# A change to a kernel

A Trainium2 kernel in raw Bass. Each change is traced through the code before it is run; then its result is given, and at the end why.

## The inputs

From the reference program:

~~~python
D_MODEL = 1024
BATCH = 1
SEQ = 1024
DEPTH = 1
GRID_W = 64
CTX_LEN = 256
A_HEADS = 4
A_DQK = 128
A_DV = 256
A_QK_WIDTH = A_HEADS * A_DQK
A_WIDTH = A_HEADS * A_DV
MLSTM_CHUNK = 128
SHORT_CONV_W = 5
B_GROUPS = 4
B_WIDTH = 1024
B_CHUNK = 128
ROWS_PER_CHUNK = B_CHUNK // GRID_W
D_FF = -(-(8 * D_MODEL) // (3 * 256)) * 256
N_MOD = 6
EPS = 1e-6
IN_SIZES = (A_QK_WIDTH, A_QK_WIDTH, A_WIDTH, A_WIDTH, 4 * A_HEADS, B_WIDTH, B_WIDTH, D_MODEL, D_MODEL)
IN_WIDTH = sum(IN_SIZES)
IN_SPLITS = tuple(int(s) for s in np.cumsum(IN_SIZES)[:-1])
kernel_name = 'hybrid_mlstm_gmlp_diffusion_block'
_drawn_inputs = setup_inputs
def setup_inputs(seed: int = 0) -> dict:
    key = jax.random.key(seed)
    ks = jax.random.split(key, 24)
    L, D = DEPTH, D_MODEL
    def nrm(k, shape, scale):
        return jax.random.normal(k, shape, jnp.float32) * scale
    gate_i = nrm(ks[11], (L, 2, A_HEADS), 0.1)
    gate_f = jnp.linspace(3.0, 6.0, A_HEADS, dtype=jnp.float32) + nrm(ks[12], (L, 2, A_HEADS), 0.1)
    gate_b = jnp.stack([gate_i, gate_f], axis=2).reshape(L, 4 * A_HEADS)
    return {
        'x': nrm(ks[0], (BATCH, SEQ, D), 1.0),
        'c': nrm(ks[1], (BATCH, D), 1.0),
        'ctx': nrm(ks[2], (BATCH, CTX_LEN, D), 1.0),
        'c_ctx': nrm(ks[3], (D,), 1.0),
        'w_ada': nrm(ks[4], (L, D, N_MOD * D), 0.5 * D ** -0.5),
        'b_ada': nrm(ks[5], (L, N_MOD * D), 0.02),
        'norm1_g': 1.0 + nrm(ks[6], (L, D), 0.1),
        'norm2_g': 1.0 + nrm(ks[7], (L, D), 0.1),
        'w_in': nrm(ks[8], (L, D, IN_WIDTH), D ** -0.5),
        'conv_w': nrm(ks[9], (L, SHORT_CONV_W, 2 * A_QK_WIDTH), SHORT_CONV_W ** -0.5),
        'conv_b': nrm(ks[10], (L, 2 * A_QK_WIDTH), 0.02),
        'gate_b': gate_b,
        'head_g': 1.0 + nrm(ks[13], (L, A_HEADS, A_DV), 0.1),
        'vnorm_g': 1.0 + nrm(ks[14], (L, B_WIDTH), 0.1),
        'w_spatial': nrm(ks[15], (L, B_GROUPS, B_CHUNK, B_CHUNK), 0.5 * B_CHUNK ** -0.5),
        'b_spatial': 1.0 + nrm(ks[16], (L, B_GROUPS, B_CHUNK), 0.1),
        'w_pa': nrm(ks[17], (L, A_WIDTH, D), A_WIDTH ** -0.5),
        'w_pb': nrm(ks[18], (L, B_WIDTH, D), B_WIDTH ** -0.5),
        'w_out': nrm(ks[19], (L, D, D), D ** -0.5),
        'w_ff1': nrm(ks[20], (L, D, D_FF), D ** -0.5),
        'w_ff3': nrm(ks[21], (L, D, D_FF), D ** -0.5),
        'w_ff2': nrm(ks[22], (L, D_FF, D), D_FF ** -0.5),
        'final_g': 1.0 + nrm(ks[23], (D,), 0.1),
    }
def setup_inputs(seed=0):
    import zlib
    import numpy as np
    out = dict(_drawn_inputs(seed))
    spreads = {}
    factors = {'ctx': 6.6,
     'c_ctx': 3.809,
     'b_ada': 2.676,
     'norm1_g': 3.007,
     'conv_b': 64.0,
     'head_g': 5.695,
     'vnorm_g': 8.0,
     'b_spatial': 4.552,
     'norm2_g': 4.788}
    for name, (base, spread) in spreads.items():
        noise = np.random.default_rng([zlib.crc32(name.encode()), seed]).standard_normal(out[name].shape)
        drawn = base * np.exp(spread * noise) if base else spread * noise
        out[name] = __import__('jax').numpy.asarray(drawn.astype(out[name].dtype))
    for name, factor in factors.items():
        out[name] = (out[name] * factor).astype(out[name].dtype)
    return out
~~~

## The kernel

This version passes the check below. Parts that the changes do not touch are left out, as marked.

~~~python
from contextlib import ExitStack
import concourse.bass as bass
from concourse import mybir
F32 = mybir.dt.float32
F32R = mybir.dt.float32r
I32 = mybir.dt.int32
ALU = mybir.AluOpType
ACT = mybir.ActivationFunctionType
AX = mybir.AxisListType.X
ds = bass.ds
P = 128
D = 1024
KT = D // P
NLAT, NCTX = 1024, 256
LT, CT = NLAT // P, NCTX // P
TT = LT + CT
HALF = 512
HEADS, DQK, DV = 4, 128, 256
L = 128
DFF = 2816
CW = 256
# ... lines 22 to 27 stand in the diff
DVA = DV + 2
QSCALE = 0.25 * DQK ** -0.5
N_H, N_V, N_U, N_PB, N_PA, N_O, N_F = 0, 12, 16, 20, 28, 36, 40
T_H, T_V, T_U, T_PB, T_PA, T_O, T_X, T_F = 0, 40, 56, 64, 80, 96, 112, 120
HT = 10
FT = 12
A, B, C = 0, 1, 2
LINKS_H, LINKS_U, LINKS_O = 76, 4, 8
MAGIC = float(0x5F3759DF)
def tile_of(direction, j):
    if direction == 0:
        return j
    return CT - 1 - j if j < CT else TT + CT - 1 - j
class Chain:
    def __init__(self, eng, semaphore):
        self.eng, self.sem, self.base, self.i, self.per, self.n = eng, semaphore, 0, 0, 0, 0
    def link(self, instruction):
        self.n += 1
        instruction.then_inc(self.sem, 1)
        self.eng.wait_ge(self.sem, self.i * self.per + (self.base + self.n))
    def enter(self, i, per):
        self.base, self.n, self.i, self.per = self.base + self.n, 0, i, per
    def leave(self, passes):
        assert self.n == self.per, (self.n, self.per)
        self.base, self.n, self.i, self.per = self.base + passes * self.per, 0, 0, 0
def build(nc, x, c, ctx, c_ctx, w_ada, b_ada, norm1_g, norm2_g, w_in, conv_w, conv_b, gate_b, head_g,
# ... lines 54 to 57 left out
    ada_v, win_v = rows_first(w_ada), rows_first(w_in)
# ... lines 59 to 62 left out
    with es:
        def sb(name, shape, dt=F32, stack=es):
            return stack.enter_context(nc.sbuf_tensor(name, shape, dt))
        def sem(name):
# ... lines 67 to 72 stand in the diff
        mod = sb("mod", [P, 6, KT])
# ... lines 74 to 82 stand in the diff
            ada_raw = [sb(f"ada_raw{k}", [P, 2 * D], stack=tmp) for k in range(4)]
        whi = [sb(f"whi{k}", [P, 8 * CW], F32R) for k in range(2)]
        wlo = [sb(f"wlo{k}", [P, 8 * CW], F32R) for k in range(2)]
        with ExitStack() as sH:
            ctx_hi = sb("ctx_hi", [P, KT, NCTX], F32R, sH)
            ctx_lo = sb("ctx_lo", [P, KT, NCTX], F32R, sH)
# ... lines 89 to 97 stand in the diff
                nM = sb("nM", [8, NLAT], stack=s1)
                nMr = sb("nMr", [8, NLAT], stack=s1)
                hc = sb("hc", [P, 5, 2, TT], stack=s1)
# ... lines 101 to 108 left out
                WB = sb("WB", [P, 2, NLAT], stack=s1)
                ktok = sb("ktok", [P, TT, DQK], stack=s1)
                vaug = sb("vaug", [P, TT, DVA], stack=s1)
# ... lines 112 to 125 stand in the diff
                    mpv = sb("mpv", [8, TT + 1], stack=s2)
                    dg8 = sb("dg8", [8, 2, 8, TT], stack=s2)
                    zer = sb("zer", [8, L], stack=s2)
                    ones8 = sb("ones8", [8, P], stack=s2)
# ... lines 130 to 172 left out
        PD = [es.enter_context(nc.psum_tensor(f"PD{s}", [P, 2 * HALF], F32)) for s in range(2)]
        PM = es.enter_context(nc.psum_tensor("PM", [P, 4 * HALF], F32))
        consts = sem("consts")
        vec_in = sem("vec_in")
        gate_in = sem("gate_in")
# ... lines 178 to 183 left out
        slot_free = [sem(f"slot_free{s}") for s in range(2)]
        dve_own = sem("dve_own")
        act_own = sem("act_own")
        pool_own = sem("pool_own")
        vecT = sem("vecT")
# ... lines 189 to 194 stand in the diff
        ada_mm = sem("ada_mm")
        adarow_ready = sem("adarow_ready")
        adacol_done = sem("adacol_done")
# ... lines 198 to 210 stand in the diff
        g5_ready = sem("g5_ready")
        head_cols = sem("head_cols")
        conv_done = sem("conv_done")
# ... lines 214 to 245 left out
        sv_done = sem("sv_done")
        y_f32 = sem("y_f32")
        y_hi_d = sem("y_hi_d")
        yb_ready = sem("yb_ready")
# ... lines 250 to 252 left out
        sg_used = sem("sg_used")
# ... lines 254 to 270 left out
        def _(sp):
            for t in range(TT):
                src = ctx_t[:, t, :] if t < CT else x_t[:, t - CT, :]
# ... lines 274 to 278 left out
            def load(n, *sources):
                for half in range(2):
                    for view, col, width in sources:
                        sp.lower_ap_dma(view[:, 4 * half:4 * half + 4, ds(col, width)])
                    sp.wait_ge(w_ready[half], n + 1)
                    at = 0
                    for view, col, width in sources:
                        dst = raw[half][:, :].rearrange("p (k n) -> p k n", k=4)[:, :, at:at + width]
                        sp.dma_start(dst, view[:, 4 * half:4 * half + 4, ds(col, width)])\
                            .then_inc(raw_in[half], 16)
                        at += width
            def load_rows(n, block_no):
                for half in range(2):
                    sp.lower_ap_dma(f2_v[:, ds(block_no * 2 + half, 1), :])
                    sp.wait_ge(w_ready[half], n + 1)
                    dst = raw[half][:, :].rearrange("p (o n) -> p o n", o=1)
                    sp.dma_start(dst, f2_v[:, ds(block_no * 2 + half, 1), :]).then_inc(raw_in[half], 16)
# ... lines 296 to 304 left out
            load_qk(0)
            with sp.Fori(0, HEADS - 1) as h:
                load_vo(h)
# ... lines 308 to 314 stand in the diff
            with sp.Fori(0, 4) as i:
                load(i + N_U, (win_v, i * CW + CU, CW))
            with sp.Fori(0, 4) as i:
                load(i * 2 + N_PB, (win_v, i * CW + CGB, CW))
# ... lines 319 to 331 left out
            last = NFB - 2
# ... lines 333 to 340 left out
        def _(pool):
            own = Chain(pool, pool_own)
            own.link(nc.gpsimd.memset(ident[:, :], 0.0))
# ... lines 344 to 363 stand in the diff
                                        base=0, pattern=[[sign, L]], channel_multiplier=-sign)\
                    .then_inc(consts, 1)
            for pad in (slice(0, PAD), slice(PAD + NLAT, 2 * PAD + NLAT)):
                nc.gpsimd.memset(work[:, :, pad], 0.0).then_inc(consts, 1)
            for pad in (slice(0, PAD), slice(PAD + NCTX, 2 * PAD + NCTX)):
                nc.gpsimd.memset(kcraw[:, pad], 0.0).then_inc(consts, 1)
            nc.gpsimd.memset(vaug[:, :, DV:DVA], 1.0).then_inc(consts, 1)
# ... lines 371 to 381 left out
            pool.wait_ge(spill, 16 * HEADS + 1)
# ... lines 383 to 400 left out
            pool.dma_start(fg[:, :], final_g.rearrange("(o n) -> o n", o=1).to_broadcast([P, D]))\
                .then_inc(fg_in, 16)
# ... lines 403 to 408 stand in the diff
            act.dma_start(rows1[80:88, :], conv_b.rearrange("o (k p) -> (o k) p", p=P)).then_inc(vec_in, 16)
            act.dma_start(rows1[88:128, :], conv_w.rearrange("o m (k p) -> (o m k) p", p=P)).then_inc(vec_in, 16)
            act.dma_start(rows2[0:8, :], head_g.rearrange("o h (k p) -> (o h k) p", p=P)).then_inc(vec_in, 16)
            act.dma_start(rows2[8:16, :], vnorm_g.rearrange("o (k p) -> (o k) p", p=P)).then_inc(vec_in, 16)
            def split_hi(raw_at, buf, free=None):
                if free is not None:
                    act.wait_ge(tile_done, free)
                for half in range(2):
                    act.wait_ge(raw_in[half], raw_at)
# ... lines 418 to 424 stand in the diff
                act.wait_ge(x_in[t], 16)
                own.link(nc.scalar.activation(xnT[:, 0, 0:D], xtok[:, t, :], ACT.Square,
                                              accum_out=rs[:, 0, t:t + 1]))
            for t in range(0, TT, 2):
                act.wait_ge(xT_done, t + 1)
# ... lines 430 to 457 stand in the diff
                act.wait_ge(tile_done, T + 2)
                nc.scalar.activation(work[:, 1, PAD:PAD + NLAT], PD[1][:, :], ACT.Copy).then_inc(slot_free[1], 1)
                act.wait_ge(tile_done, T + 3)
                nc.scalar.activation(kcraw[:, PAD:PAD + NCTX], PD[0][:, 0:NCTX], ACT.Copy)\
                    .then_inc(slot_free[0], 1)
                act.wait_ge(conv_done, h * 3 + 1)
                nc.scalar.activation(WB[:, 0, :], qT[:, :], ACT.Tanh, scale=0.5).then_inc(th_done, 1)
                def v_out(n):
                    s = (3 + n) % 2
                    act.wait_ge(tile_done, T + (4 + n))
                    nc.scalar.activation(vaug[:, 2 * n:2 * n + 2, 0:DV],
                                         PD[s][:, :].rearrange("p (t n) -> p t n", t=2)[:, :, 0:DV],
                                         ACT.Copy).then_inc(slot_free[s], 1)
                act.wait_ge(conv_done, h * 3 + 2)
                nc.scalar.activation(WB[:, 1, :], kT[:, NCTX:], ACT.Tanh, scale=0.5).then_inc(th_done, 1)
                v_out(0)
                act.wait_ge(conv_done, h * 3 + 3)
                nc.scalar.activation(junkH[:, :], kT[:, 0:NCTX], ACT.Tanh, scale=0.5).then_inc(th_done, 1)
# ... lines 476 to 479 left out
                for d in range(2):
                    act.wait_ge(nm_ready, h * 2 + (d + 1))
                    for t in range(LT):
                        at = d * NLAT + t * L
                        i = nc.scalar.activation(WB[:, d, t * L:(t + 1) * L], PM[:, at:at + L], ACT.Exp,
                                                 bias=hc[:, 3, d, CT + t:CT + t + 1])
# ... lines 486 to 489 left out
                for d in range(2):
                    for t in range(LT):
                        at = PAD + t * L
                        i = nc.scalar.activation(work[:, d, at:at + L], work[:, d, at:at + L], ACT.Exp,
                                                 bias=hc[:, 0, d, CT + t:CT + t + 1])
                i.then_inc(d_ready, 1)
                for m in range(2):
                    act.wait_ge(spill, h * 16 + 1)
                    act.wait_ge(tile_done, T + (9 + m))
                    nc.scalar.activation(sgo[:, m, :], PD[m][:, :], ACT.Tanh, scale=0.5).then_inc(slot_free[m], 1)
# ... lines 500 to 512 stand in the diff
                    if cc == 0:
                        split_next(i * 2 + (N_V + 1), B, i * 8 + T_V)
                    else:
                        split_next(i * 2 + (N_V + 2), A, i * 8 + (T_V + 4))
                    for p in range(4):
                        act.wait_ge(tile_done, i * 8 + (T_V + 4 * cc + p + 1))
# ... lines 519 to 526 left out
            nc.scalar.activation(wsp_hi[:, :, :], PM[:, HALF:2 * HALF].rearrange("p (g t) -> p g t", g=4),
                                 ACT.Copy).then_inc(wsp_hi_d, 1)
# ... lines 529 to 613 left out
            for t in range(LT):
                act.wait_ge(slot_free[t % 2], (T_F + 4 + FT * (NFB - 1) + t) // 2 + 2)
                own.link(nc.scalar.activation(junkF[:, :], xs[:, t, :], ACT.Square, accum_out=rs[:, 0, t:t + 1]))
        @block.vector
# ... lines 618 to 625 stand in the diff
                for _ in range(3):
                    own.link(v.tensor_tensor(t, y, y, ALU.mult))
                    own.link(v.tensor_tensor(t, t, a, ALU.mult))
                    own.link(v.tensor_scalar(t, t, -0.5, 1.5, ALU.mult, ALU.add))
                    own.link(v.tensor_tensor(y, y, t, ALU.mult))
            def split_lo(n, buf):
                for half in range(2):
                    at = slice(half * 4 * CW, (half + 1) * 4 * CW)
                    dve.wait_ge(hi_done, n * 2 + (half + 1))
                    v.tensor_tensor(wlo[buf][:, at], raw[half][:, :], whi[buf][:, at].bitcast(F32),
                                    ALU.subtract).then_inc(w_ready[half], 1)
            dve.wait_ge(vecT, 1)
            own.link(v.tensor_copy(cols2[:, :], PM[:, P:P + 16]))
            v.tensor_copy(cols[:, :], PM[:, 0:P]).then_inc(cols_ready, 1)
            dve.wait_ge(cth_ready, 1)
            dve.wait_ge(cols_ready, 1)
            flat = csil[:, :, :].rearrange("p s k -> p (s k)")
# ... lines 643 to 653 stand in the diff
                    .then_inc(xT_read[1], 1)
            dve.wait_ge(ada_mm, KT)
            v.tensor_copy(xtok[0:2, 0:2, :].rearrange("p a b -> p (a b)"), PM[0:2, :]).then_inc(adarow_ready, 1)
            dve.wait_ge(adacol_done, 1)
# ... lines 658 to 708 stand in the diff
                at = slice(j * L, (j + 1) * L)
                own.link(v.tensor_tensor_scan(mrow[:, at], urow[:, at], urow[:, at], mpv[:, j:j + 1],
                                              ALU.max, ALU.max))
                end = slice((j + 1) * L - 1, (j + 1) * L)
# ... lines 713 to 722 left out
            v.tensor_copy(mrow[:, NCTX:], brow[:, TT * P - 1:NCTX - 1:-1]).then_inc(row_ready, 1)
# ... lines 724 to 726 left out
            for k, g in ((0, 4), (1, 3)):
                on_all = PM[:, 160 + 80 * k:240 + 80 * k].rearrange("p (r j) -> p r j", j=TT)
                v.tensor_copy(G5[:, g, 0:4, :], on_all[:, 0:4, :])
                v.tensor_copy(G5[:, g, 4:8, 0:CT], on_all[:, 4:8, CT - 1::-1])
                i = v.tensor_copy(G5[:, g, 4:8, CT:], on_all[:, 4:8, TT - 1:CT - 1:-1])
                i.then_inc(pm_free, 1)
            dve.wait_ge(pm_free, 2)
# ... lines 734 to 740 stand in the diff
                              G5[:, :, :, :].rearrange("p g (d h) t -> p g d (h t)", d=2)[:, :, :, ds(h * TT, TT)])
                taps = cols[:, 80:128].rearrange("p (m t) -> p m t", t=8)
                v.tensor_copy(cwh[:, 0, :].unsqueeze(2), taps[:, :, ds(h, 1)])
                v.tensor_copy(cwh[:, 1, :].unsqueeze(2), taps[:, :, ds(h + HEADS, 1)])
                v.tensor_scalar(hgh[:, :], cols2[:, ds(h * 2, 2)], 0.5, None, ALU.mult)
                for d in range(2):
# ... lines 747 to 753 stand in the diff
                    for m in range(1, TAPS):
                        i = v.scalar_tensor_tensor(out=dst, in0=src[:, m:m + width],
                                                   scalar=cwh[:, which, m + 1:m + 2], in1=dst,
                                                   op0=ALU.mult, op1=ALU.add)
# ... lines 758 to 774 left out
                v.scalar_tensor_tensor(out=kT[:, 0:NCTX], in0=junkH[:, :], scalar=1.0, in1=kT[:, 0:NCTX],
                                       op0=ALU.add, op1=ALU.mult).then_inc(qk_ready, 1)
# ... lines 777 to 788 left out
                dve.wait_ge(s_done, h + 1)
                dve.wait_ge(d_ready, h + 1)
# ... lines 791 to 796 stand in the diff
                            continue
                        bank = PM[:, (2 + d) * HALF:(2 + d) * HALF + DVA - 1]
# ... lines 799 to 801 left out
                        else:
                            dve.wait_ge(c_ready, h * 18 + (2 * j + d - 1))
                            t = tile_of(d, j)
                            v.scalar_tensor_tensor(out=Cst[:, d, (j + 1) % 2, 0:DVA - 1],
                                                   in0=Cst[:, d, j % 2, 0:DVA - 1], scalar=hc[:, 4, d, t:t + 1],
                                                   in1=bank, op0=ALU.mult, op1=ALU.add).then_inc(c_ready, 1)
                    if j < CT:
                        continue
                    for d in range(2):
# ... lines 811 to 813 left out
                        dve.wait_ge(num_done, h * 16 + (2 * (j - CT) + d + 1))
# ... lines 815 to 818 left out
                        first = (j - CT < LT // 2)
# ... lines 820 to 826 left out
                dve.wait_ge(act_own, h * LT + (TT + 1 + LT))
# ... lines 828 to 832 left out
                for m in range(2):
                    dve.wait_ge(sgo_ready, h * 2 + (m + 1))
# ... lines 835 to 841 stand in the diff
                    q = i * 2 + cc
                    for k in range(KT):
# ... lines 844 to 847 left out
                        else:
                            dve.wait_ge(ada2_used, q * KT + (k + 2))
                            v.scalar_tensor_tensor(out=Tacc[:, :], in0=ada2[k % 2][:, :],
                                                   scalar=csil[:, 0, k:k + 1], in1=Tacc[:, :],
                                                   op0=ALU.mult, op1=ALU.add).then_inc(ada2_used, 1)
                    dve.wait_ge(T_mm, q + 1)
                    v.tensor_tensor(mod[:, ds(q + 2, 1), :], PM[:, 0:KT].rearrange("p (o k) -> p o k", o=1),
                                    cols[:, ds(q * KT + 48, KT)].unsqueeze(1), ALU.add).then_inc(mod_ready, 1)
# ... lines 856 to 858 left out
            dve.wait_ge(act_own, TT + 1 + HEADS * LT + LT)
# ... lines 860 to 891 left out
            with dve.Fori(0, 4) as i:
                for m in range(2):
                    split_lo(i * 2 + (N_PB + 1 + m), B if m == 0 else A)
                for m in range(2):
                    at = Mb[:, ds(i * 2 + m, 1), :]
# ... lines 897 to 905 left out
            with dve.Fori(0, 4) as i:
                for m in range(2):
                    split_lo(i * 2 + (N_PA + 1 + m), B if m == 0 else A)
                    at = Mb[:, ds(i * 2 + m, 1), :]
# ... lines 910 to 1004 left out
        def _(pe):
            mm = nc.tensor.matmul
# ... lines 1007 to 1014 left out
            def channels(s, n, buf, m, hi, lo, tile_wait=None):
                w = [q[buf][:, :].rearrange("p (k n) -> p k n", k=KT)[:, :, m * P:(m + 1) * P]
                     for q in (whi, wlo)]
                width = NCTX if hi is ctx_hi else HALF
                for k in range(KT):
                    if k % 4 == 0:
                        ready(n, k // 4)
                    if tile_wait is not None:
                        tile_wait(k)
                    for step, (wk, src) in enumerate(((w[0], hi), (w[0], lo), (w[1], hi))):
                        for e, part in enumerate(halves(src, k)):
                            i = mm(PD[s][:, e * HALF:e * HALF + width], wk[:, k, :], part,
                                   start=(k == 0 and step == 0), stop=(k == KT - 1 and step == 2))
                i.then_inc(tile_done, 1)
            def tokens(s, n, buf, hi, lo, tiles, wait=None):
                w = [q[buf][:, :].rearrange("p (k n) -> p k n", k=KT) for q in (whi, wlo)]
                for e, t in enumerate(tiles):
                    at = slice(t * P, (t + 1) * P)
# ... lines 1033 to 1044 left out
            nc.tensor.transpose(PM[:, P:P + 16], rows2[:, :], ident[0:16, 0:16]).then_inc(vecT, 1)
            for t in range(TT):
                pe.wait_ge(xn_ready, t + 1)
                if t >= 2:
                    pe.wait_ge(xT_read[t % 2], t // 2)
# ... lines 1050 to 1054 left out
            for k in range(KT):
# ... lines 1056 to 1059 left out
                i.then_inc(ada_mm, 1)
            pe.wait_ge(adarow_ready, 1)
            for j in range(2 * KT):
# ... lines 1063 to 1091 stand in the diff
                        at = 80 * kind + 8 * t + 4 * d
                        mm(PM[:, at:at + 4], rows[0:8, t * P:(t + 1) * P], ident[0:8, 4 * d:4 * d + 4],
# ... lines 1094 to 1106 stand in the diff
                pe.wait_ge(pm_free, h * 2 + 2)
                for d, rows in ((0, nM), (1, nMr)):
                    for e in range(2):
                        at = d * NLAT + e * HALF
# ... lines 1111 to 1113 left out
                free(3)
                tokens(1, n + 1, B, ctx_hi, ctx_lo, (0, 1))
# ... lines 1116 to 1124 stand in the diff
                for t in range(TT):
# ... lines 1126 to 1136 stand in the diff
                    pe.wait_ge(slot_free[s], h * 5 + 5)
                for j in range(TT):
# ... lines 1139 to 1151 left out
                    for d in range(2):
# ... lines 1153 to 1155 left out
                        pe.wait_ge(c_ready, h * 18 + (2 * j + d - 1))
                        if j > CT:
                            pe.wait_ge(h_written, h * 16 + (2 * (j - CT) + d - 1))
# ... lines 1159 to 1170 stand in the diff
            with pe.Fori(0, 2) as i:
                for cc in range(2):
                    for p in range(4):
                        pe.wait_ge(slot_free[p % 2], i * 4 + (T_V // 2 + 2 * cc + p // 2 + 1))
# ... lines 1175 to 1178 left out
                    for k in range(KT):
                        last = mm(PM[:, k:k + 1], Tacc[:, k * P:(k + 1) * P], one1[:, :], start=True, stop=True)
                    last.then_inc(T_mm, 1)
# ... lines 1182 to 1185 left out
            with pe.Fori(0, 2) as i:
                for jj in range(4):
# ... lines 1188 to 1194 left out
                    for c8 in range(LT):
                        dst = PM[:, b * NLAT + c8 * P:b * NLAT + (c8 + 1) * P].unsqueeze(1)
                        for step, (src, wk) in enumerate(((vn_hi[b], wsp_hi), (vn_hi[b], wsp_lo),
                                                          (vn_lo[b], wsp_hi))):
                            last = mm(dst, src[:, c8, :], wk[:, g, :], start=(step == 0), stop=(step == 2))
# ... lines 1200 to 1216 left out
            def broadcast_gate(count):
                pe.wait_ge(diag_ready, count)
                pe.wait_ge(ones_ready, 1)
                for e in range(2):
                    last = mm(PM[:, e * HALF:(e + 1) * HALF], onesP[:, :], diag[:, 4 * e:4 * e + 4, :],
# ... lines 1222 to 1233 left out
            for k in range(KT):
                free(T_X + k)
                for t in range(LT):
                    last = nc.tensor.transpose(PD[k % 2][:, t * P:(t + 1) * P], xn[:, t, k * P:(k + 1) * P],
                                               ident[:, :])
                last.then_inc(tile_done, 1)
            def down(T, n):
                w = [q[C][:, :].rearrange("p (k n) -> p k n", k=2) for q in (whi, wlo)]
                for t in range(LT):
                    pe.wait_ge(slot_free[t % 2], T[t])
                    at = slice(t * P, (t + 1) * P)
                    for k in range(2):
                        if t == 0:
                            ready(n, k)
                        for step, (src, wk) in enumerate(((f_hi, w[0]), (f_hi, w[1]), (f_lo, w[0]))):
                            for e in range(2):
                                last = mm(PD[t % 2][:, e * HALF:(e + 1) * HALF], src[:, k, at],
# ... lines 1251 to 1290 left out
~~~

## The check

Each version is built for the chip and then run in the instruction-level simulator with its race detector on. The run must end, and the outputs must be finite and agree with the reference within bounds. A version can fail by a data race, a semaphore race, a deadlock, NaN or inf, wrong values, a read of memory that it has not written, or a refusal by the build. The simulator fills memory that was never written with NaN and refuses most reads of bytes that still belong to an earlier tile.

## Change 1, to the kernel above

~~~diff
--- before.py
+++ after.py
@@ -22,6 +22,7 @@
 NFB = DFF // CW
 EPS = 1e-6
 TAPS = 5
+GM = 40
 PAD = TAPS // 2
 CQ, CK, CV, CO, CG, CU, CVB, CGA, CGB = 0, 512, 1024, 2048, 3072, 3088, 4112, 5136, 6160
 NEG = -1.0e30
@@ -67,6 +68,7 @@
             return es.enter_context(nc.semaphore(name))
         ident = sb("ident", [P, P])
         one1 = sb("one1", [P, 1])
+        gb8 = sb("gb8", [8, 2])
         cols = sb("cols", [P, P])
         cols2 = sb("cols2", [P, 16])
         csil = sb("csil", [P, 2, KT])
@@ -74,9 +76,14 @@
         b1 = sb("b1", [P, 2, 2 * KT])
         a1 = sb("a1", [P, 2, KT])
         a2 = sb("a2", [P, KT])
-        note = sb("note", [P, 12])
+        note = sb("note", [P, 16])
         rs = sb("rs", [P, 4, 16])
         R_hi = sb("R_hi", [P, KT, NLAT], F32R)
+        with ExitStack() as tmp:
+            rows1 = sb("rows1", [P, P], stack=tmp)
+            rows2 = sb("rows2", [16, P], stack=tmp)
+            wg = sb("wg", [P, KT, 16], stack=tmp)
+            wgz = sb("wgz", [P, KT, 2, GM], stack=tmp)
         R_lo = sb("R_lo", [P, KT, NLAT], F32R)
         raw = [sb(f"raw{k}", [P, 4 * CW]) for k in range(2)]
         with ExitStack() as tmp:
@@ -89,9 +96,9 @@
             with ExitStack() as s0:
                 xtok = sb("xtok", [P, TT, D], stack=s0)
                 xnT = sb("xnT", [P, KT, TT * P], stack=s0)
-                rows1 = sb("rows1", [P, P], stack=s0)
-                rows2 = sb("rows2", [16, P], stack=s0)
                 cth = sb("cth", [P, 2 * KT], stack=s0)
+                wg_hi = sb("wg_hi", [P, KT, 2, GM], F32R, s0)
+                wg_lo = sb("wg_lo", [P, KT, 2, GM], F32R, s0)
             with ExitStack() as s1:
                 mask = sb("mask", [P, 2, L], stack=s1)
                 G5 = sb("G5", [P, 5, 8, TT], stack=s1)
@@ -112,14 +119,8 @@
                 Cst = sb("Cst", [P, 2, 2, DVA], stack=s1)
                 junkH = sb("junkH", [P, DV], stack=s1)
                 with ExitStack() as s2:
-                    jrev = sb("jrev", [P, P], stack=s2)
-                    wg = sb("wg", [P, KT, 16], stack=s2)
-                    wg_hi = sb("wg_hi", [P, KT, 16], F32R, s2)
-                    wg_lo = sb("wg_lo", [P, KT, 16], F32R, s2)
-                    gbb = sb("gbb", [P, 16], stack=s2)
-                    gt = sb("gt", [P, TT, 2, 2, HEADS], stack=s2)
-                    gw = sb("gw", [P, 2, TT, 2 * HEADS], stack=s2)
-                    Gp = sb("Gp", [P, 2, 2, TT, 8], stack=s2)
+                    frow = sb("frow", [8, TT * P], stack=s2)
+                    lrow = sb("lrow", [8, TT * P], stack=s2)
                     urow = sb("urow", [8, TT * P], stack=s2)
                     brow = sb("brow", [8, TT * P], stack=s2)
                     mrow = sb("mrow", [8, TT * P], stack=s2)
@@ -189,6 +190,7 @@
         cols_ready = sem("cols_ready")
         cth_ready = sem("cth_ready")
         csil_ready = sem("csil_ready")
+        mod1_ready = sem("mod1_ready")
         xn_ready = sem("xn_ready")
         xT_done = sem("xT_done")
         xT_read = [sem(f"xT_read{s}") for s in range(2)]
@@ -198,13 +200,13 @@
         h_ready = sem("h_ready")
         h_hi = sem("h_hi")
         h_lo = sem("h_lo")
+        wgz_ready = sem("wgz_ready")
         wg_hi_done = sem("wg_hi_done")
+        f_copied = sem("f_copied")
         wg_ready = sem("wg_ready")
         gates_mm = sem("gates_mm")
         sig_arg = sem("sig_arg")
         sig_ln = sem("sig_ln")
-        gp_ready = sem("gp_ready")
-        grow_done = sem("grow_done")
         row_ready = sem("row_ready")
         gcol_done = sem("gcol_done")
         exp_arg = sem("exp_arg")
@@ -308,7 +310,7 @@
                 load_qk(h + 1)
                 spill_ya(h)
             load_vo(HEADS - 1)
-            load(N_V, (win_v, CVB, CW))
+            load(N_V, (win_v, CVB, DQK), (win_v, CVB + DQK, DQK))
             spill_ya(HEADS - 1)
             with sp.Fori(1, 4) as i:
                 load(i + N_V, (win_v, i * CW + CVB, CW))
@@ -344,20 +346,19 @@
             nc.gpsimd.affine_select(out=ident[:, :], in_=ident[:, :], compare_op=ALU.not_equal, fill=1.0,
                                     base=0, pattern=[[-1, P]], channel_multiplier=1).then_inc(consts, 1)
             nc.gpsimd.memset(one1[:, :], 1.0).then_inc(consts, 1)
+            nc.gpsimd.memset(wgz[:, :, :, :], 0.0).then_inc(consts, 1)
             credits = 0
             for s, count in ((w_ready[0], 1), (w_ready[1], 1), (spill, 1), (ada2_used, 2), (mod_ready, 1),
-                             (sv_done, 2), (yb_ready, 2), (sg_used, 1)):
+                             (sv_done, 2), (yb_ready, 2), (sg_used, 1),
+                             (slot_free[0], 1), (slot_free[1], 1)):
                 for _ in range(count):
                     nc.gpsimd.memset(note[:, credits:credits + 1], 0.0).then_inc(s, 1)
                     credits += 1
             pool.wait_ge(h_lo, 2 * KT)
-            own.link(nc.gpsimd.memset(jrev[:, :], 0.0))
-            nc.gpsimd.affine_select(out=jrev[:, :], in_=jrev[:, :], compare_op=ALU.not_equal, fill=1.0,
-                                    base=1 - P, pattern=[[1, P]], channel_multiplier=1).then_inc(consts, 1)
+            pool.wait_ge(gates_mm, 1)
             nc.gpsimd.memset(zer[:, :], 0.0).then_inc(consts, 1)
             nc.gpsimd.memset(ones8[:, :], 1.0).then_inc(consts, 1)
             nc.gpsimd.memset(mpv[:, :], 0.0).then_inc(consts, 1)
-            nc.gpsimd.memset(Gp[:, :, :, :, :], 0.0).then_inc(consts, 1)
             own.link(nc.gpsimd.memset(mask[:, :, :], 0.0))
             for d, sign in ((0, 1), (1, -1)):
                 nc.gpsimd.affine_select(out=mask[:, d, :], in_=mask[:, d, :], compare_op=ALU.is_ge, fill=NEG,
@@ -403,6 +404,12 @@
         @block.scalar
         def _(act):
             own = Chain(act, act_own)
+            act.dma_start(wg[:, :, :], win_v[:, :, CG:CG + 16]).then_inc(gate_in, 16)
+            for d in range(2):
+                for kind in range(2):
+                    at = 8 * d + 4 * kind
+                    act.dma_start(gb8[4 * d:4 * d + 4, kind:kind + 1],
+                                  gate_b[:, at:at + 4].rearrange("o (h e) -> (o h) e", e=1)).then_inc(gate_in, 16)
             for at, v in ((0, c), (8, c_ctx.rearrange("(o n) -> o n", o=1)), (16, norm1_g), (24, norm2_g)):
                 act.dma_start(rows1[at:at + KT, :], v.rearrange("o (k p) -> (o k) p", p=P)).then_inc(vec_in, 16)
             act.dma_start(rows1[32:80, :], b_ada.rearrange("o (k p) -> (o k) p", p=P)).then_inc(vec_in, 16)
@@ -418,7 +425,7 @@
                     nc.scalar.activation(whi[buf][:, half * 4 * CW:(half + 1) * 4 * CW], raw[half][:, :],
                                          ACT.Copy).then_inc(hi_done, 1)
             def split_next(n, buf, free):
-                split_hi(n * 16 + 80, buf, free)
+                split_hi(n * 16 + 96, buf, free)
             act.wait_ge(cols_ready, 1)
             nc.scalar.activation(cth[:, :], cols[:, 0:2 * KT], ACT.Tanh, scale=0.5).then_inc(cth_ready, 1)
             for t in range(TT):
@@ -430,28 +437,30 @@
                 nc.scalar.activation(xnT[:, :, t * P:(t + 1) * P],
                                      PD[0][:, :].rearrange("p (k t) -> p k t", k=KT), ACT.Copy)\
                     .then_inc(xT_read[0], 1)
-            for n in range(2 * KT):
-                k = n % KT
-                act.wait_ge(h_ready, n + 1)
-                dst, src = (R_hi[:, k, :], xnT[:, k, NCTX:]) if n < KT else (ctx_hi[:, k, :], xnT[:, k, 0:NCTX])
-                nc.scalar.activation(dst, src, ACT.Copy).then_inc(h_hi, 1)
-            act.wait_ge(h_lo, 2 * KT)
-            act.dma_start(wg[:, :, :], win_v[:, :, CG:CG + 16]).then_inc(gate_in, 16)
-            act.dma_start(gbb[:, :], gate_b.to_broadcast([P, 16])).then_inc(gate_in, 16)
-            act.wait_ge(gate_in, 32)
-            nc.scalar.activation(wg_hi[:, :, :], wg[:, :, :], ACT.Copy).then_inc(wg_hi_done, 1)
+            act.wait_ge(wgz_ready, 4)
+            nc.scalar.activation(wg_hi[:, :, :, :], wgz[:, :, :, :], ACT.Copy).then_inc(wg_hi_done, 1)
+            act.wait_ge(mod1_ready, 1)
+            act.wait_ge(xT_read[1], TT // 2)
+            act.wait_ge(xT_read[0], TT // 2)
+            for k in range(KT):
+                for s, dst, src in ((0, R_hi, xnT[:, k, NCTX:]), (1, ctx_hi, xnT[:, k, 0:NCTX])):
+                    nc.scalar.activation(dst[:, k, :], src, ACT.Identity, scale=a1[:, s, k:k + 1],
+                                         bias=b1[:, s, k:k + 1]).then_inc(h_hi, 1)
+            act.wait_ge(ada_mm, KT)
+            split_hi(32, A)
+            act.wait_ge(gates_mm, 1)
+            for (at, width), src in (((0, NCTX), PM[32:GM, NLAT:NLAT + NCTX]), ((NCTX, NLAT), PM[32:GM, 0:NLAT])):
+                nc.scalar.activation(frow[:, at:at + width], src, ACT.Copy).then_inc(f_copied, 1)
             act.wait_ge(sig_arg, 1)
-            own.link(nc.scalar.activation(gw[:, 1, :, :], gw[:, 0, :, :], ACT.Exp, scale=-1.0))
-            nc.scalar.activation(gw[:, 1, :, :], gw[:, 1, :, :], ACT.Ln, bias=1.0).then_inc(sig_ln, 1)
+            own.link(nc.scalar.activation(lrow[:, :], lrow[:, :], ACT.Exp, scale=-1.0))
+            nc.scalar.activation(lrow[:, :], lrow[:, :], ACT.Ln, bias=1.0).then_inc(sig_ln, 1)
             act.wait_ge(exp_arg, 1)
             nc.scalar.activation(G5[:, 1, :, :], G5[:, 1, :, :], ACT.Exp).then_inc(g5_ready, 1)
             nc.scalar.activation(G5[:, 2, :, :], G5[:, 2, :, :], ACT.Exp, scale=-1.0).then_inc(g5_ready, 1)
             nc.scalar.activation(G5[:, 4, :, :], G5[:, 4, :, :], ACT.Exp).then_inc(g5_ready, 1)
-            act.wait_ge(consts, 14)
+            act.wait_ge(consts, 13)
             with act.Fori(0, HEADS) as h:
                 T = h * HT + T_H
-                act.wait_ge(slot_free[1], h * 5 + 1)
-                split_hi(h * 64 + 32, A)
                 act.wait_ge(tile_done, T + 1)
                 nc.scalar.activation(work[:, 0, PAD:PAD + NLAT], PD[0][:, :], ACT.Copy).then_inc(slot_free[0], 1)
                 split_hi(h * 64 + 48, B)
@@ -500,13 +509,13 @@
                     act.wait_ge(slot_free[m], h * 5 + 6)
                     nc.scalar.activation(sgo[:, m, :], sgo[:, m, :], ACT.Identity, scale=hgh[:, m:m + 1],
                                          bias=hgh[:, m:m + 1]).then_inc(sgo_ready, 1)
+                split_hi(h * 64 + 96, A)
                 own.enter(h, LT)
                 for n, t in enumerate((4, 3, 5, 2, 6, 1, 7, 0)):
                     act.wait_ge(h_written, h * 16 + (10 + n // 2 * 2))
                     own.link(nc.scalar.activation(junkH[:, :], Hh[:, t, :], ACT.Square,
                                                   accum_out=rs[:, 0, t:t + 1]))
                 own.leave(HEADS)
-            split_next(N_V, A, T_V)
             act.wait_ge(pm_free, 10)
             with act.Fori(0, 2) as i:
                 for cc in range(2):
@@ -618,8 +627,8 @@
         def _(dve):
             own = Chain(dve, dve_own)
             v = nc.vector
-            def rsqrt(n, count):
-                s, a, y, t = (rs[:, k, 0:n] for k in range(4))
+            def rsqrt(n, count, first=0):
+                s, a, y, t = (rs[:, k, first:n] for k in range(4))
                 own.link(v.tensor_scalar(a, s, 1.0 / count, EPS, ALU.mult, ALU.add))
                 own.link(v.tensor_scalar(t.bitcast(I32), a.bitcast(I32), 1, None, ALU.logical_shift_right))
                 own.link(v.tensor_scalar(y.bitcast(I32), t.bitcast(I32), -1.0, MAGIC, ALU.mult, ALU.add))
@@ -643,11 +652,22 @@
             own.link(v.scalar_tensor_tensor(out=flat, in0=cth[:, :], scalar=1.0, in1=cols[:, 0:2 * KT],
                                             op0=ALU.add, op1=ALU.mult))
             v.tensor_scalar(flat, flat, 0.5, None, ALU.mult).then_inc(csil_ready, 1)
-            dve.wait_ge(act_own, TT)
-            rsqrt(TT, D)
-            for t in range(TT):
-                v.tensor_scalar(xtok[:, t, :], xtok[:, t, :], rs[:, 2, t:t + 1], None, ALU.mult)\
-                    .then_inc(xn_ready, 1)
+            for first, end in ((0, 4), (4, 7), (7, TT)):
+                dve.wait_ge(act_own, end)
+                rsqrt(end, D, first)
+                for t in range(first, end):
+                    v.tensor_scalar(xtok[:, t, :], xtok[:, t, :], rs[:, 2, t:t + 1], None, ALU.mult)\
+                        .then_inc(xn_ready, 1)
+            dve.wait_ge(gate_in, 16 * 5)
+            dve.wait_ge(consts, 3)
+            for kind in range(2):
+                for d in range(2):
+                    at = 32 * kind + 4 * d
+                    i = v.tensor_copy(wgz[:, :, d, at:at + 4], wg[:, :, 8 * d + 4 * kind:8 * d + 4 * kind + 4])
+                    i.then_inc(wgz_ready, 1)
+            dve.wait_ge(wg_hi_done, 1)
+            v.tensor_tensor(wg_lo[:, :, :, :], wgz[:, :, :, :], wg_hi[:, :, :, :].bitcast(F32), ALU.subtract)\
+                .then_inc(wg_ready, 1)
             for t in range(1, TT, 2):
                 dve.wait_ge(xT_done, t + 1)
                 v.tensor_copy(xnT[:, :, t * P:(t + 1) * P], PD[1][:, :].rearrange("p (k t) -> p k t", k=KT))\
@@ -658,51 +678,45 @@
             own.link(v.tensor_tensor(b1[:, :, :], PM[:, 0:4 * KT].rearrange("p (j s) -> p s j", s=2),
                                      cols[:, 32:48].unsqueeze(1).to_broadcast([P, 2, 2 * KT]), ALU.add))
             for s in range(2):
-                own.link(v.scalar_tensor_tensor(out=a1[:, s, :], in0=b1[:, s, KT:2 * KT], scalar=1.0,
-                                                in1=cols[:, 16:24], op0=ALU.add, op1=ALU.mult))
+                i = v.scalar_tensor_tensor(out=a1[:, s, :], in0=b1[:, s, KT:2 * KT], scalar=1.0,
+                                           in1=cols[:, 16:24], op0=ALU.add, op1=ALU.mult)
+                if s == 0:
+                    own.link(i)
+            i.then_inc(mod1_ready, 1)
+            dve.wait_ge(mod1_ready, 1)
             dve.wait_ge(xT_read[0], TT // 2)
             dve.wait_ge(xT_read[1], TT // 2)
+            h32 = xtok[:, :, :].rearrange("p t n -> p (t n)")
             for n in range(2 * KT + 1):
                 if n < 2 * KT:
-                    k, s = n % KT, n // KT
-                    span = xnT[:, k, NCTX:] if s == 0 else xnT[:, k, 0:NCTX]
-                    v.tensor_scalar(span, span, a1[:, s, k:k + 1], b1[:, s, k:k + 1], ALU.mult, ALU.add)\
-                        .then_inc(h_ready, 1)
+                    k, s = n // 2, n % 2
+                    src = xnT[:, k, NCTX:] if s == 0 else xnT[:, k, 0:NCTX]
+                    at = k * TT * P + (0 if s == 0 else NLAT)
+                    v.tensor_scalar(h32[:, at:at + (NLAT if s == 0 else NCTX)], src, a1[:, s, k:k + 1],
+                                    b1[:, s, k:k + 1], ALU.mult, ALU.add).then_inc(h_ready, 1)
                 if n >= 1:
-                    k, s = (n - 1) % KT, (n - 1) // KT
+                    k, s = (n - 1) // 2, (n - 1) % 2
+                    at = k * TT * P + (0 if s == 0 else NLAT)
                     dve.wait_ge(h_hi, n)
-                    if s == 0:
-                        v.tensor_tensor(R_lo[:, k, :], xnT[:, k, NCTX:], R_hi[:, k, :].bitcast(F32),
-                                        ALU.subtract).then_inc(h_lo, 1)
-                    else:
-                        v.tensor_tensor(ctx_lo[:, k, :], xnT[:, k, 0:NCTX], ctx_hi[:, k, :].bitcast(F32),
-                                        ALU.subtract).then_inc(h_lo, 1)
-            dve.wait_ge(wg_hi_done, 1)
-            v.tensor_tensor(wg_lo[:, :, :], wg[:, :, :], wg_hi[:, :, :].bitcast(F32), ALU.subtract)\
-                .then_inc(wg_ready, 1)
+                    dve.wait_ge(h_ready, n)
+                    hi, lo = ((R_hi, R_lo), (ctx_hi, ctx_lo))[s]
+                    v.tensor_tensor(lo[:, k, :], h32[:, at:at + (NLAT if s == 0 else NCTX)],
+                                    hi[:, k, :].bitcast(F32), ALU.subtract).then_inc(h_lo, 1)
+            split_lo(N_H, A)
             dve.wait_ge(gates_mm, 1)
-            own.link(v.tensor_tensor(gt[:, :, :, :, :].rearrange("p t d k h -> p t (d k h)"),
-                                     PM[:, 0:16 * TT].rearrange("p (t g) -> p t g", g=16),
-                                     gbb[:, :].unsqueeze(1).to_broadcast([P, TT, 16]), ALU.add))
-            f_gates = gt[:, :, :, 1, :]
-            shape4 = [P, TT, 2, HEADS]
-            fw = [gw[:, k, :, :].rearrange("p t (d h) -> p t d h", d=2) for k in range(2)]
-            own.link(v.tensor_scalar(fw[0], f_gates, -1.0, None, ALU.mult))
-            v.tensor_tensor(fw[0], fw[0], f_gates, ALU.max).then_inc(sig_arg, 1)
-            dve.wait_ge(consts, 7)
-            for d in range(2):
-                v.tensor_copy(Gp[:, 0, d, :, 4 * d:4 * d + 4], gt[:, :, d, 0, :]).then_inc(gp_ready, 1)
+            own.link(v.tensor_scalar(urow[:, 0:NCTX], PM[0:8, NLAT:NLAT + NCTX], gb8[:, 0:1], None, ALU.add))
+            own.link(v.tensor_scalar(urow[:, NCTX:], PM[0:8, 0:NLAT], gb8[:, 0:1], None, ALU.add))
+            dve.wait_ge(f_copied, 2)
+            own.link(v.tensor_scalar(frow[:, :], frow[:, :], gb8[:, 1:2], None, ALU.add))
+            v.scalar_tensor_tensor(out=lrow[:, :], in0=frow[:, :], scalar=-1.0, in1=frow[:, :],
+                                   op0=ALU.mult, op1=ALU.max).then_inc(sig_arg, 1)
             dve.wait_ge(sig_ln, 1)
-            for d in range(2):
-                own.link(v.tensor_scalar(fw[0][:, :, d, :], f_gates[:, :, d, :], 0.0, None, ALU.min))
-                v.tensor_tensor(Gp[:, 1, d, :, 4 * d:4 * d + 4], fw[0][:, :, d, :], fw[1][:, :, d, :],
-                                ALU.subtract).then_inc(gp_ready, 1)
-            dve.wait_ge(grow_done, 1)
-            v.tensor_copy(urow[:, 0:D], PD[0][0:8, :]).then_inc(slot_free[0], 1)
-            v.tensor_copy(urow[:, D:], PD[1][0:8, 0:NCTX]).then_inc(slot_free[1], 1)
+            own.link(v.scalar_tensor_tensor(out=frow[:, :], in0=frow[:, :], scalar=0.0, in1=lrow[:, :],
+                                            op0=ALU.min, op1=ALU.subtract))
+            dve.wait_ge(consts, 6)
             for j in range(TT):
                 at = slice(j * L, (j + 1) * L)
-                i = v.tensor_tensor_scan(brow[:, at], PM[0:8, at], zer[:, :], 0.0, ALU.add, ALU.add)
+                i = v.tensor_tensor_scan(brow[:, at], frow[:, at], zer[:, :], 0.0, ALU.add, ALU.add)
             own.link(i)
             own.link(v.tensor_tensor(urow[:, :], urow[:, :], brow[:, :], ALU.subtract))
             for j in range(TT):
@@ -734,7 +748,7 @@
             own.link(v.tensor_tensor(G5[:, 1, :, :], G5[:, 0, :, :], G5[:, 4, :, :], ALU.subtract))
             v.tensor_tensor(G5[:, 4, :, :], G5[:, 3, :, :], G5[:, 4, :, :], ALU.subtract).then_inc(exp_arg, 1)
             dve.wait_ge(g5_ready, 3)
-            dve.wait_ge(consts, 14)
+            dve.wait_ge(consts, 13)
             with dve.Fori(0, HEADS) as h:
                 own.enter(h, LINKS_H)
                 v.tensor_copy(hc[:, :, :, :],
@@ -747,7 +761,6 @@
                     i = v.tensor_copy(selm[:, d, :], ident[0:8, ds(h + HEADS * d, 1)].to_broadcast([8, P]))
                 i.then_inc(head_cols, 1)
                 dve.wait_ge(head_cols, h + 1)
-                split_lo(h * 3 + N_H, A)
                 def conv(dst, src, which, width):
                     own.link(v.tensor_scalar(dst, src[:, 0:width], cwh[:, which, 1:2], cwh[:, which, 0:1],
                                              ALU.mult, ALU.add))
@@ -791,6 +804,7 @@
                 for d in range(2):
                     v.tensor_tensor(work[:, d, PAD:PAD + NLAT], PM[:, 0:NLAT], work[:, d, PAD:PAD + NLAT],
                                     ALU.mult).then_inc(sw_ready, 1)
+                split_lo(h * 3 + (N_H + 3), A)
                 for j in range(TT):
                     for d in range(2):
                         if j == TT - 1:
@@ -835,7 +849,6 @@
                     v.tensor_tensor(sgo[:, m, :], PM[:, m * NLAT:(m + 1) * NLAT], sgo[:, m, :], ALU.mult)\
                         .then_inc(pm_free, 1)
                 own.leave(HEADS)
-            split_lo(N_V, A)
             with dve.Fori(0, 2) as i:
                 for cc in range(2):
                     split_lo(i * 2 + (N_V + 1 + cc), B if cc == 0 else A)
@@ -1063,29 +1076,25 @@
                 i = mm(PM[:, 2 * j:2 * j + 2], xtok[0:2, j // KT, (j % KT) * P:(j % KT + 1) * P], ident[0:2, 0:2],
                        start=True, stop=True)
             i.then_inc(adacol_done, 1)
-            pe.wait_ge(h_lo, 2 * KT)
             pe.wait_ge(wg_ready, 1)
-            for t in range(TT):
-                hi, lo = (ctx_hi, ctx_lo) if t < CT else (R_hi, R_lo)
-                at = slice(t * P, (t + 1) * P) if t < CT else slice((t - CT) * P, (t - CT + 1) * P)
-                for k in range(KT):
-                    for step, (src, wk) in enumerate(((hi, wg_hi), (hi, wg_lo), (lo, wg_hi))):
-                        i = mm(PM[:, 16 * t:16 * t + 16], src[:, k, at], wk[:, k, :],
-                               start=(k == 0 and step == 0), stop=(k == KT - 1 and step == 2))
+            for k in range(KT):
+                pe.wait_ge(h_lo, 2 * k + 2)
+                for d in range(2):
+                    for step, (wk, src, csrc) in enumerate(((wg_hi, R_hi, ctx_hi), (wg_hi, R_lo, ctx_lo),
+                                                            (wg_lo, R_hi, ctx_hi))):
+                        if d == 0:
+                            parts = (src[:, k, 0:HALF], src[:, k, HALF:], csrc[:, k, :])
+                        else:
+                            parts = (src[:, k, NLAT - 1:HALF - 1:-1], src[:, k, HALF - 1::-1], csrc[:, k, ::-1])
+                        for at, part in zip((0, HALF, NLAT), parts):
+                            i = mm(PM[0:GM, at:at + (HALF if at < NLAT else NCTX)], wk[:, k, d, :], part,
+                                   start=(k == 0 and step == 0 and d == 0),
+                                   stop=(k == KT - 1 and step == 2 and d == 1))
             i.then_inc(gates_mm, 1)
-            pe.wait_ge(consts, 3)
-            for kind in range(2):
-                pe.wait_ge(gp_ready, 2 * kind + 2)
-                for j in range(TT):
-                    if kind == 1:
-                        dst = PM[0:8, j * L:(j + 1) * L]
-                    else:
-                        dst = PD[j // KT][0:8, (j % KT) * L:(j % KT + 1) * L]
-                    for d, order in ((0, ident), (1, jrev)):
-                        i = mm(dst, Gp[:, kind, d, tile_of(d, j), :], order[:, :], start=(d == 0), stop=(d == 1))
-            i.then_inc(grow_done, 1)
+            for m in range(2):
+                pe.wait_ge(slot_free[m], 1)
+                channels(m, N_H, A, m, R_hi, R_lo)
             pe.wait_ge(row_ready, 1)
-            pe.wait_ge(consts, 5)
             for kind, (fwd, bwd) in enumerate(((urow, revr), (brow, mrow))):
                 for t in range(TT):
                     for d, rows in ((0, fwd), (1, bwd)):
@@ -1094,13 +1103,10 @@
                            start=True, stop=True)
             mm(PM[:, 160:320], ones8[:, :], dg8[:, :, :, :].rearrange("p k r j -> p (k r j)"),
                start=True, stop=True).then_inc(gcol_done, 1)
-            with pe.Fori(0, HEADS) as h:
+            def head(h, last):
                 def free(c):
                     pe.wait_ge(slot_free[c % 2], h * 5 + (c // 2 + 1))
                 n = h * 3 + N_H
-                for m in range(2):
-                    free(m)
-                    channels(m, n, A, m, R_hi, R_lo)
                 free(2)
                 channels(0, n, A, 1, ctx_hi, ctx_lo)
                 pe.wait_ge(head_cols, h + 1)
@@ -1116,9 +1122,6 @@
                 for p in range(4):
                     free(4 + p)
                     tokens(p % 2, n + 1, B, R_hi, R_lo, (2 * p, 2 * p + 1))
-                for m in range(2):
-                    free(8 + m)
-                    channels(m, n + 2, A, m, R_hi, R_lo)
                 pe.wait_ge(qk_ready, h * 2 + 2)
                 pe.wait_ge(nm_ready, h * 2 + 2)
                 pe.wait_ge(wb_ready, h + 1)
@@ -1126,11 +1129,15 @@
                     at = t * P if t < CT else NLAT + (t - CT) * P
                     i = nc.tensor.transpose(PM[:, at:at + P], kT[:, t * P:(t + 1) * P], ident[:, :])
                 i.then_inc(ktr_done, 1)
+                free(8)
+                channels(0, n + 2, A, 0, R_hi, R_lo)
                 pe.wait_ge(ktok_ready, h * 2 + 1)
                 for t in range(LT):
                     i = mm(PM[:, t * L:(t + 1) * L], kT[:, NCTX + t * L:NCTX + (t + 1) * L],
                            qT[:, t * L:(t + 1) * L], start=True, stop=True)
                 i.then_inc(s_done, 1)
+                free(9)
+                channels(1, n + 2, A, 1, R_hi, R_lo)
                 pe.wait_ge(ktok_ready, h * 2 + 2)
                 pe.wait_ge(kw_ready, h * 2 + 2)
                 for s in range(2):
@@ -1159,12 +1166,19 @@
                         mm(bank, work[:, d, PAD + lat:PAD + lat + L], vaug[:, t, 0:DVA - 1], start=True, stop=False)
                         mm(bank, WB[:, d, lat:lat + L], Cst[:, d, j % 2, 0:DVA - 1], start=False, stop=True)\
                             .then_inc(num_done, 1)
+                if not last:
+                    for m in range(2):
+                        free(10 + m)
+                        channels(m, n + 3, A, m, R_hi, R_lo)
                 pe.wait_ge(hn_ready, h + 1)
                 for m in range(2):
                     for t in range(LT):
                         at = m * NLAT + t * P
                         i = nc.tensor.transpose(PM[:, at:at + P], Hh[:, t, m * P:(m + 1) * P], ident[:, :])
                 i.then_inc(yt_done, 1)
+            with pe.Fori(0, HEADS - 1) as h:
+                head(h, False)
+            head(HEADS - 1, True)
             def free(T):
                 pe.wait_ge(slot_free[T % 2], T // 2 + 1)
             pe.wait_ge(pm_free, 2 * HEADS + 2)
~~~

### Trace

1. Hunks in order.
   - GM=40, `gb8`, and `note` grows to 16. `rows1`, `rows2`, `wg`, `wgz` now share bytes with `R_lo`; `wg_hi`, `wg_lo` move to `s0`.
   - `s2` swaps `jrev`…`Gp` for `frow`, `lrow`. New semaphores are `mod1_ready`, `wgz_ready`, `f_copied`; `gp_ready`, `grow_done` go.
   - SP: load `N_V` becomes two DMAs per half.
   - Pool: `wgz` memset, two `slot_free` credits, a `gates_mm` wait, renumbered `consts`.
   - ACT: early gate DMAs, `wg_hi` after the even-tile copies, fused `R_hi`/`ctx_hi`, `split_hi(32, A)`, `frow` copies, and the next head's split inside the head.
   - DVE: `rsqrt` in three pieces, the `wgz`/`wg_lo` block before the odd-tile copies, `h32` in `xtok`, gates in rows, `split_lo` moved.
   - PE: gates into PM[0:40], the first q/k tiles hoisted, o tiles moved, the next head's tiles at the end of the head.

2. Aliased bytes under `R_lo`: 512+512+512+2560 = 4096, which is `R_lo[:, 0, :]`. The first overwrite is DVE's `h_lo` step. Before it DVE has waited `vecT` (PE's transposes of the rows), `gate_in` 80 (the `wg` DMA plus four `gb8` DMAs) and `wg_hi_done` (ACT's read of `wgz`). The bytes are free by then.

3. `consts`: ident 1, one1 2, wgz 3, zer 4, ones8 5, mpv 6, mask 7-8, four pads 9-12, vaug 13. The waits 3, 6 and 13 match. Pool cannot reach 4 before `h_lo` 16 and `gates_mm` 1.

4. Credits: 11+2 = 13 columns, within `note`'s 16. ACT increments `slot_free` only after a `tile_done` whose PE tile waited for value 1, so Pool's credit is always first.

5. `raw_in`: head h's q/k needs 64h+32, so the next head's needs 64h+96. For h=3 this is 288 = 256+32, supplied by the doubled `N_V` load. `split_next(13)` gives 208+96 = 304, consistent.

6. SBUF at `s0`: small tensors 512+4+8+512+64+64+192+128+64+32+64+256 = 1900. Then `R_hi` and `R_lo` 65536, `raw` 8192, `whi`/`wlo` 32768, `ctx_hi`/`ctx_lo` 16384, for a sum of 124780. `s0` is 40960+40960+64+2560+2560 = 87104. The total of 211884 is under the limit of about 212,800. The `s1`+`s2` total grows by 5568, but it includes lines left out and cannot be formed.

7. Startup order of the xT phase, where DVE gained a block. Does each engine still progress?
   - PE, per tile t: `pe.wait_ge(xn_ready, t + 1)`; if t>=2 also `pe.wait_ge(xT_read[t % 2], t // 2)`. The transposes into `PD[t % 2]`, with `xT_done`, are in omitted lines, but the ACT and DVE waits of t+1 fix one count per tile.
   - ACT: `for t in range(0, TT, 2): act.wait_ge(xT_done, t + 1)`, copy, `then_inc(xT_read[0], 1)`. Only after this loop come `act.wait_ge(wgz_ready, 4)` and the `wg_hi` copy with `.then_inc(wg_hi_done, 1)`.
   - DVE: three `rsqrt` pieces, ten `xn_ready` increments, `gate_in` 80, `consts` 3, four `wgz_ready` increments, then `dve.wait_ge(wg_hi_done, 1)`, and only afterwards `for t in range(1, TT, 2)` with `then_inc(xT_read[1], 1)`.

8. Run by hand. ACT finishes ten squares, so DVE makes `xn_ready` 10, sets `wgz_ready` to 4 and stops at `wg_hi_done` 1.
   - PE t=0 fills PD[0], `xT_done` 1. PE t=1 fills PD[1], `xT_done` 2.
   - ACT t=0 copies, `xT_read[0]` 1. PE t=2 passes on `xT_read[0]` >= 1, `xT_done` 3. ACT t=2 copies, `xT_read[0]` 2.
   - PE t=3 needs `xT_read[1]` >= 1, and the value is 0.
   - ACT t=4 needs `xT_done` >= 5, and the value is 3.
   - DVE needs `wg_hi_done` 1, which ACT issues only after t=8.
   So PE waits for DVE, DVE for ACT and ACT for PE.

9. Could something else raise one of the three? `xT_read[1]` might have a credit, but Pool's list is printed in full (`w_ready`, `spill`, `ada2_used`, `mod_ready`, `sv_done`, `yb_ready`, `sg_used`, `slot_free`) and has none. The DVE lines from `rsqrt` to the odd copies are all printed, and the `wg_hi` line is the only printed increment of `wg_hi_done`. ACT cannot pass its t=4 wait, since its stream is in order. In the code before the change DVE went from `xn_ready` straight to the odd copies, and its `wg_hi_done` wait stood after the `h_lo` loop. The cycle is new and holds on every schedule.

10. Remaining places, briefly.
    - The fused `R_hi` write reads `xnT` after `mod1_ready` and both `xT_read` waits. `h32` overwrites `xtok` after `adacol_done`.
    - The gate matmuls have M=40 at PM[0:40]. Each of three banks has its own start at k=0, step 0, d=0, and they add over both directions because `wgz` is zero elsewhere.
    - ACT reads PM[32:40] into `frow` at partition 0, while DVE reads PM[0:8] of the same banks. These are different quadrants, and the Trainium skill's PSUM page says different quadrants of one bank run clean.
    - The in-head `split_hi(h * 64 + 96, A)` follows `tile_done` T+10, so buffer A is free. DVE's matching `split_lo` needs only PE's o tiles, which precede the C loop, so there is no cycle there.

11. Weighing: the first thing met is the three-way wait of steps 7 to 9, during startup and before any gate or head work. The possible `s1`+`s2` space overrun cannot be shown from the printed lines. The forecast is a deadlock: PE at `xT_read[1]` >= 1, ACT at `xT_done` >= 5, DVE at `wg_hi_done` >= 1.

Verdict before the run: it deadlocks (chance of passing: 2 in 100).

### Result

The version deadlocked.

~~~text
DeadlockException: Deadlock detected!
simulate(): machine quiescent with 35 timeline(s) still parked — deadlock:
  core 0 I-1596: parked on SemWait { wait: SyncWait { sync_type: semaphore, id: 144, ant_name: Some("wg_hi_done"), wait_mode: sem_ge_imm, wait_value: Some(1), wait_reg: None }, receive_overhead_ns: 7 }
  core 0 I-3495: parked on SemWait { wait: SyncWait { sync_type: semaphore, id: 136, ant_name: Some("xT_read1"), wait_mode: sem_ge_imm, wait_value: Some(1), wait_reg: None }, receive_overhead_ns: 29 }
[cut]
~~~

## Trying a fix

Steps 7 to 9 found it. The message shows parked waits on `wg_hi_done` for 1 (DVE's) and on `xT_read1` for 1 (PE's tile 3); the cut part likely holds ACT's wait for `xT_done`. Only DVE's early `wg_hi_done` wait with `wg_lo` needs to follow the odd copies.

~~~diff
--- before.py
+++ after.py
@@ -666,11 +666,11 @@
                     i = v.tensor_copy(wgz[:, :, d, at:at + 4], wg[:, :, 8 * d + 4 * kind:8 * d + 4 * kind + 4])
                     i.then_inc(wgz_ready, 1)
-            dve.wait_ge(wg_hi_done, 1)
-            v.tensor_tensor(wg_lo[:, :, :, :], wgz[:, :, :, :], wg_hi[:, :, :, :].bitcast(F32), ALU.subtract)\
-                .then_inc(wg_ready, 1)
             for t in range(1, TT, 2):
                 dve.wait_ge(xT_done, t + 1)
                 v.tensor_copy(xnT[:, :, t * P:(t + 1) * P], PD[1][:, :].rearrange("p (k t) -> p k t", k=KT))\
                     .then_inc(xT_read[1], 1)
+            dve.wait_ge(wg_hi_done, 1)
+            v.tensor_tensor(wg_lo[:, :, :, :], wgz[:, :, :, :], wg_hi[:, :, :, :].bitcast(F32), ALU.subtract)\
+                .then_inc(wg_ready, 1)
             dve.wait_ge(ada_mm, KT)
             v.tensor_copy(xtok[0:2, 0:2, :].rearrange("p a b -> p (a b)"), PM[0:2, :]).then_inc(adarow_ready, 1)
~~~

DVE now drains the odd tiles without waiting for ACT, so PE reaches `xT_done` 10, ACT ends its even copies and raises `wg_hi_done`, and `wg_lo` follows. It still precedes the first `R_lo` write, so the aliased `wgz` is intact, and no count changes. The deadlock stopped the run before the gate rows and the heads, so a race or a wrong value there may have been hidden; the printed waits look sound, and a pass is the likelier outcome. Chance of passing: 76 in 100.

The patched version passed the check.

The pass confirms that the wait cycle is gone and that the gate rows and heads, which the deadlock hid, stand in the simulator; the patched version was not run on a chip. The patch cures the fault, keeping the early `wgz` copies; `wg_lo` now stands behind the odd copies but still ahead of the `h_lo` loop. DVE's odd copies still depend on ACT's even copies through PE's `xT_done`; what they no longer stand behind is the wait for `wg_hi_done`. The try's "Only" is too narrow: ACT's `wgz_ready` wait and `wg_hi` copy could instead go between its squares and its even copies (not run).

## Why change 1 failed

The deciding rule comes from the code: each engine stops at its own wait, and the only increments that could release it stand behind other stopped waits. Before the change, DVE's odd copies stood ahead of its wait on ACT, so the two PD slots were always drained. The Trainium skill's hang page lists unsatisfiable semaphore waits as a cause of hangs, so a chip would hang too (not run).

The trace in hindsight. The forecast was right, and by the real cause. Steps 7 and 8 decided it, and step 9 excluded a credit on `xT_read[1]` from Pool's printed list. The recount agrees: 4096 aliased bytes, `consts` 3, 6 and 13, 13 note columns, 288 and 304 on `raw_in`. Step 8 rests in part on left-out PE lines for the `xT_done` increments; the parked `xT_read1` wait fits that reading. The `s1`+`s2` space doubt of steps 6 and 11 is settled, since the failing version reached simulation. The last closure of step 10 says too little: the in-head `split_lo` needs more than PE's o tiles, since it waits for ACT's `hi_done`, and behind that for SP's next load on `raw_in` and for ACT's `spill` wait. That no cycle lies there is borne out by the pass of the patched version, which keeps those lines; the other closures agree with it too.

To carry over. When a produce-and-wait block is moved ahead of a loop in one engine's stream, check whether the increment it waits for stands behind another engine's loop that needs this engine's later copies, following the slot semaphores until every slot has been reused at least once.
